# A change to a kernel

A Trainium2 kernel in raw Bass. Each change is traced through the code before it is run; then its result is given, and at the end why.

## The inputs

From the reference program:

~~~python
D_MODEL = 2048
BATCH = 1
SEQ = 256
DEPTH = 1
MIX_WIDTH = D_MODEL
DIFF_WIDTH = MIX_WIDTH // 2
MLA_WIDTH = MIX_WIDTH - DIFF_WIDTH
DIFF_HEAD_DIM = 64
DIFF_V_DIM = 2 * DIFF_HEAD_DIM
DIFF_HEADS = DIFF_WIDTH // DIFF_V_DIM
DIFF_ROT_DIM = DIFF_HEAD_DIM // 4
ROPE_THETA = 500000.0
LAMBDA_INIT_STD = 0.1
MLA_V_DIM = 128
MLA_HEADS = MLA_WIDTH // MLA_V_DIM
MLA_NOPE_DIM = 128
MLA_ROPE_DIM = 64
MLA_ROPE_THETA = 10000.0
Q_LORA_RANK = D_MODEL // 4
KV_LORA_RANK = D_MODEL // 8
D_FF = 4 * D_MODEL
Q_BLOCK = 128
NORM_EPS = 1e-6
N_MOD = 6
DIFF_Q_COLS = DIFF_HEADS * 2 * DIFF_HEAD_DIM
DIFF_K_COLS = DIFF_HEADS * 2 * DIFF_HEAD_DIM
DIFF_V_COLS = DIFF_HEADS * DIFF_V_DIM
IN_COLS = DIFF_Q_COLS + DIFF_K_COLS + DIFF_V_COLS + Q_LORA_RANK + KV_LORA_RANK + MLA_ROPE_DIM
FOX_HEADS = 8
FOX_HEAD_DIM = 128
FOX_WIDTH = FOX_HEADS * FOX_HEAD_DIM
NSA_HEADS = 8
NSA_KV_GROUPS = 2
NSA_HPG = NSA_HEADS // NSA_KV_GROUPS
NSA_QK_DIM = 192
NSA_V_DIM = 128
CMP_BLOCK = 32
def setup_inputs(seed=0):
    out = dict(first_inputs(seed))
    for name, value in second_inputs(seed + 1).items():
        if name != "x":
            out[name + "_2"] = value
    return out
def setup_inputs(seed=0):
    import zlib
    import numpy as np
    out = dict(_drawn_inputs(seed))
    spreads = {}
    factors = {'g_norm_mix': 8.0,
     'lambda_q1': 200.0,
     'lambda_k1': 64.0,
     'lambda_q2': 8.0,
     'lambda_k2': 8.0,
     'g_diff_sub': 6.597,
     'g_q_a': 8.0,
     'g_kv_a': 8.0,
     'g_norm_ffn': 3.283,
     'norm_attn_2': 5.527,
     'fox_f_bias_2': 64.0,
     'fox_q_gain_2': 8.0,
     'fox_k_gain_2': 8.0,
     'nsa_q_gain_2': 8.0,
     'nsa_kc_gain_2': 8.0,
     'nsa_ks_gain_2': 8.0,
     'nsa_kw_gain_2': 8.0,
     'cmp_pe_k_2': 8.0,
     'cmp_pe_v_2': 42.794,
     'norm_ffn_2': 4.033}
    for name, (base, spread) in spreads.items():
        noise = np.random.default_rng([zlib.crc32(name.encode()), seed]).standard_normal(out[name].shape)
        drawn = base * np.exp(spread * noise) if base else spread * noise
        out[name] = __import__('jax').numpy.asarray(drawn.astype(out[name].dtype))
    for name, factor in factors.items():
        out[name] = (out[name] * factor).astype(out[name].dtype)
    return out
~~~

## The kernel

This version passes the check below. Parts that the changes do not touch are left out, as marked.

~~~python
from contextlib import ExitStack
import numpy as np
import concourse.bass as bass
from concourse import mybir
F32 = mybir.dt.float32
F32R = mybir.dt.float32r
I32 = mybir.dt.int32
U8 = mybir.dt.uint8
ACT = mybir.ActivationFunctionType
ALU = mybir.AluOpType
AX = mybir.AxisListType.X
P = 128
D = 2048
KD = D // P
T = 256
NT = T // P
CW = 512
RING = 4
# ... lines 19 to 25 left out
QH = 192
# ... lines 27 to 31 left out
FOX_W = 1024
# ... lines 33 to 38 left out
GROUPS, HPG = 2, 4
CMP, STRIDE, NB, HID = 32, 16, 15, 256
# ... lines 41 to 46 left out
GATE_M, GATE_F = 3, 5
FOX_FIRST, FOX_STEP = 5, 4
# ... lines 49 to 58 stand in the diff
CMP_SCORES = (26, 27, 28, 29)
CMP_LOADS = 10
# ... lines 61 to 67 left out
class At:
    def __init__(self, k, m=0, i=0):
        self.k, self.m, self.i = k, m, i
    def __add__(self, d):
        return At(self.k + d, self.m, self.i)
    def times(self, f, base=0):
        return At(self.k * f + base, self.m * f, self.i)
    def slot(self, ring):
        assert self.m % ring == 0
        return self.k % ring
    def round(self, ring):
        return At(self.k // ring, self.m // ring, self.i)
    def val(self, d=0):
        return self.i * self.m + (self.k + d) if self.m else self.k + d
    def known(self):
        return self.m == 0
class Counts:
    def __init__(self):
        self.load = self.half = self.acc = 0
# ... lines 87 to 107 left out
def build(nc, A, out):
    ctx = ExitStack()
    with ctx:
        sems = {}
        def S(name):
            if name not in sems:
                sems[name] = ctx.enter_context(nc.semaphore(name))
            return sems[name]
        def sb(name, shape, dt=F32):
            return ctx.enter_context(nc.sbuf_tensor(name, shape, dt))
        ident = sb("ident", [P, P])
        upper = sb("upper", [P, P])
        ones = sb("ones", [P, P])
        vecA = sb("vecA", [P, P])
        vecB = sb("vecB", [P, 72])
        modT = sb("modT", [P, 96])
        gmod = sb("gmod", [P, 2 * KD])
# ... lines 125 to 130 stand in the diff
        sind = sb("sind", [P, NT, 8])
        dist = sb("dist", [P, CAUSAL])
        cmask = sb("cmask", [P, CAUSAL])
        fbias = sb("fbias", [P, HEADS])
        mxs = sb("mxs", [P, 64])
        sums = sb("sums", [P, 64])
        rcp = sb("rcp", [P, 64])
        x = sb("x_residual", [P, NT, D])
        raw = sb("w_raw", [P, RING, 4, CW])
# ... lines 140 to 153 left out
        c_wide = place("c_wide", [P, KD, 32], F32, 44)
        ada_rows = [place(f"ada_rows{g}", [P, CW], F32, 46 + 2 * g) for g in range(2)]
        lams = place("lams", [P, 4, 64], F32, 40)
        rowsA = place("rowsA", [P, P], F32, 16)
        rowsB = place("rowsB", [96, P], F32, 16.5)
# ... lines 159 to 164 left out
        xs = place("xs", [P, NT, D], F32, 20)
# ... lines 166 to 262 left out
        tp_both = ctx.enter_context(nc.psum_tensor("tp", [P, 2, CW], F32))
        sc_both = ctx.enter_context(nc.psum_tensor("sc", [P, 2, CW], F32))
        tp = [tp_both[:, b, :] for b in range(2)]
        sc = [sc_both[:, b, :] for b in range(2)]
# ... lines 267 to 282 left out
        at = 0
# ... lines 284 to 290 left out
        NROWS = at
        SMALL = 7 + len(row) + 4 + 4
# ... lines 293 to 300 left out
            return slice(lo, lo + 64), qbT[lo:lo + 64, h:h + 2, :], lamb[lo:lo + 64, 9:10]
# ... lines 302 to 314 stand in the diff
                    first_load[nth, q] = at
                    at += 1
                if q in FIRST_MACS[nth]:
                    first_mac[nth, q] = at
                    at += 1
            for j in range(FIRST_TILES[name] // 2):
                first_at[nth, j] = FIRST_ORDER.index((nth, j)) if nth < 2 else first_end[-1] + j
            first_end.append(first_at[nth, FIRST_TILES[name] // 2 - 1] + 1)
        FIRST_HALVES, FIRST_LOADS = first_end[-1], at
        FIRST_RUN = FIRST_ORDER + tuple((nth, j) for nth in range(2, len(FIRST)) for j in range(FIRST_TILES[FIRST[nth][0]] // 2))
        def first_part(nth):
            name, col = FIRST[nth]
# ... lines 327 to 338 left out
        at = 0
        for nth, (kind, c) in enumerate(MERGE):
            merge_first[kind, c], merge_nth[kind, c] = at, nth
# ... lines 342 to 349 stand in the diff
            return L.round(RING).times(16).val(16 + 16 * more)
        hi_done, lo_done, half_used = S("hi_done"), S("lo_done"), S("half_used")
        acc_free = [S(f"acc_free{b}") for b in range(2)]
        tp_full = [S(f"tp_full{b}") for b in range(2)]
        tp_free = [S(f"tp_free{b}") for b in range(2)]
        class Ring:
            def __init__(self, sp):
                self.sp, self.last = sp, []
            def __call__(self, L, dst, src, freed_by, count):
                if len(self.last) == RING:
                    sem, value = self.last.pop(0)
                    self.sp.wait_ge(sem, value.val())
                self.last.append((freed_by, count))
                self.sp.dma_start(dst, src).then_inc(raw_loaded[L.slot(RING)], 16)
# ... lines 364 to 367 left out
        def load_chunk(ring, w, row0, col, width, nk, h, L, between=None):
# ... lines 369 to 394 left out
        def act_halves(act, nk, width, h, L, after=None, where=(), done=0):
# ... lines 396 to 402 left out
        def dve_halves(dve, nk, width, h, L, after=None, where=(), mac=None, done=0):
# ... lines 404 to 437 left out
        def pe_halves(pe, nk, width, h, a, st_hi, st_lo, before=None, after=None, lo_there=None, first_tile=None, done=0):
# ... lines 439 to 450 left out
        def pe_transposes(pe, use, blocks):
            b, r = use.slot(2), use.round(2)
            if not r.known() or r.k:
                pe.wait_ge(tp_free[b], r.val())
# ... lines 455 to 457 left out
            last.then_inc(tp_full[b], 1)
        def uses_before(upto, b):
            return (upto + 1 - b) // 2
        def tp_wait(eng, use):
            eng.wait_ge(tp_full[use.slot(2)], use.round(2).val(1))
            return tp[use.slot(2)], tp_free[use.slot(2)]
        wide_full, wide_free = S("wide_full"), [S(f"wide_free{b}") for b in range(2)]
        def tail_bank(eng, use, u):
            if u % 4 < 2:
                return tp_wait(eng, At(use + 2 * (u // 4) + u % 4))
# ... lines 468 to 471 left out
        def _(sp):
            n = Counts()
            ring = Ring(sp)
            mac_done = S("mac_done")
            macs_so_far = 0
            def ada(m, L):
                group, k = ADA_ORDER[m.k // KD], At(m.k % KD, m.m, m.i)
# ... lines 479 to 489 stand in the diff
                done = At(n.half + first_at[nth, min(2 * q + 2, nk // 2) - 1] + 1)
                if name == "w_in":
                    src = A[name][0][CW * q:CW * q + P * k, col:col + width].rearrange("(k p) n -> p k n", p=P)
                    ring(L, raw[:, L.slot(RING), 0:k, 0:width], src, lo_done, done)
                    return
                w, size, lo, count = {"q_rope": (A["w_q_b"], QH, P, HEADS), "q_nope": (A["w_q_b"], QH, 0, 4),
                                      "k_nope": (A["w_kv_b"], T, 0, 4), "v": (A["w_kv_b"], T, P, 4)}[name]
                src = w[0].rearrange("(k p) (h d) -> p k h d", p=P, d=size)[:, :, col:col + count, lo:lo + CW // count]
                dst = raw[:, L.slot(RING), 0:k, :].rearrange("p k (h d) -> p k h d", h=count)
                ring(L, dst[:, 0], src[:, 0], lo_done, done)
                for row in range(1, k):
                    sp.dma_start(dst[:, row], src[:, row]).then_inc(raw_loaded[L.slot(RING)], 16)
            def weights(w, chunks, nk, row0=0, col0=0, uniform=None, widths={}, macs=0, macs_at_end=False):
# ... lines 503 to 517 left out
                macs_so_far += macs * chunks
            def gate_bias(position, nth):
                group = ADA_ORDER[position]
                sp.wait_ge(S("gate_zero"), nth)
                sp.dma_start(acc_ada[position][0:1, :],
                             A["b_ada"][0][group * D:(group + 1) * D].rearrange("(r c) -> r c", r=1)).then_inc(
                                 S("gate_bias"), 16)
# ... lines 525 to 534 stand in the diff
                    ada_side(macs_so_far)
                    macs_so_far += 1
            for nth in range(len(FIRST)):
                if nth == 2:
                    gate_bias(GATE_M, 1)
                for q in range(-(-FIRST_TILES[FIRST[nth][0]] // 4)):
                    if (nth, q) not in FRONT_WEIGHTS.values():
# ... lines 542 to 569 left out
            for kind, c in MERGE:
                w, col = {"gate_a": (w2, GA0), "gate_b": (w2, GB0), "up_a": (A["w_up_fox_2"][0], 0),
# ... lines 572 to 612 left out
        def _(pool):
            link = Chain(pool, S("pool_order"))
            link(nc.gpsimd.memset(rowsB[:], 0.0))
            pool.sem_inc(S("tables_made"), 1)
            link(nc.gpsimd.memset(ident[:], 0.0))
            nc.gpsimd.affine_select(out=ident[:], in_=ident[:], pattern=[[-1, P]], compare_op=ALU.not_equal, fill=1.0,
                                    base=0, channel_multiplier=1).then_inc(S("tables_made"), 1)
# ... lines 620 to 627 left out
            last.then_inc(S("tables_made"), 1)
# ... lines 629 to 632 left out
            for lo, width, base in ((0, P, 0), (P, T, P)):
                for tile, fill in ((dist, NEG), (cmask, -NEG)):
                    last = nc.gpsimd.affine_select(out=tile[:, lo:lo + width], in_=tile[:, lo:lo + width],
                                                   pattern=[[-1, width]], compare_op=ALU.is_ge, fill=fill, base=base,
# ... lines 637 to 643 stand in the diff
            pool.wait_ge(S("cmp_in"), 1)
            link(nc.gpsimd.iota(distc[:], pattern=[[P, NT], [-STRIDE, NB]], base=1 - CMP, channel_multiplier=1,
# ... lines 646 to 653 left out
        def _(act):
            n = Counts()
            link = Chain(act, S("act_order"))
            act.dma_start(rowsA[0:96, :], A["b_ada"][0].rearrange("(r c) -> r c", c=P)).then_inc(S("rowsA_loaded"), 16)
            act.dma_start(rowsA[96:112, :], A["c"][0].rearrange("(r c) -> r c", c=P)).then_inc(S("rowsA_loaded"), 16)
            act.dma_start(rowsA[112:128, :], A["g_norm_mix"][0].rearrange("(r c) -> r c", c=P)).then_inc(
                S("rowsA_loaded"), 16)
            act.wait_ge(S("vec_made"), 1)
            nc.scalar.activation(stat[:, 0:16], vecA[:, 96:112], ACT.Sigmoid).then_inc(S("c_sigmoid"), 1)
            for t, vec in enumerate(("lambda_q1", "lambda_k1", "lambda_q2", "lambda_k2")):
                act.dma_start(lams[:, t, :], A[vec].partition_broadcast(P).rearrange("p a b -> p (a b)")).then_inc(
                    S("small_loaded"), 16)
            act.dma_start(fbias[:], A["fox_f_bias_2"].partition_broadcast(P).rearrange("p a b -> p (a b)")).then_inc(
# ... lines 667 to 699 left out
            def scaled(tag, chunks):
                for c in chunks:
                    cols = slice(c * CW, (c + 1) * CW)
# ... lines 703 to 709 left out
            def norm_under(tag, squares, made, piece):
                def after(j):
                    if j == 0:
                        nc.scalar.activation(stat[:, 15:16], ident[:, 0:1], ACT.Sqrt)
                    elif j == 1:
                        squares()
                        norm(tag)
                        act.wait_ge(S("mod_made"), made)
                        piece(0)
                        piece(1)
                    else:
                        piece(j)
                        if j == 2:
                            scaled(tag, range(2, 4))
# ... lines 724 to 730 stand in the diff
                        k = 2 * p + kk
                        last = nc.scalar.activation(
                            ttmp[p % 2][:, kk, :], bank[:, kk * T:(kk + 1) * T], ACT.Identity if shift is not None else ACT.Copy,
                            scale=scale[:, k:k + 1], **({"bias": shift[:, k:k + 1]} if shift is not None else {}))
                    last.then_inc(free, 1)
                return piece
# ... lines 737 to 790 left out
            def gained_hi(tag, first_use, gain0):
                def piece(p):
                    bank, _ = tp_wait(act, At(first_use + p))
# ... lines 794 to 798 left out
                return piece
            for c in range(4):
# ... lines 801 to 815 stand in the diff
                for t in range(NT):
                    if name in ("q_nope", "k_nope"):
                        to = (qnT if name == "q_nope" else knT)[:, col + 2 * t:col + 2 * t + 2, :].rearrange("p a b -> p (a b)")
                    elif name == "w_in":
                        to = proj[:, t, col:col + width]
                    else:
                        to = q_rope[:, t, :] if name == "q_rope" else v_tok[:, t, P * col:P * col + CW]
                    nc.scalar.activation(to, acc[nth % 2][:, t, 0:width], ACT.Copy,
                                         scale=MLA_SCALE if name == "q_nope" else 1.0).then_inc(acc_free[nth % 2], 1)
            def heads_turned(u, dst, pair, scale):
                bank, free = tp_wait(act, At(use + u))
# ... lines 827 to 835 left out
            def latent_hi(u, k0, name):
                bank, _ = tp_wait(act, At(use + u))
# ... lines 838 to 842 left out
            def head_step(g):
                h = head_at(g, 4)
                if h is not None:
                    act.wait_ge(S("diff_max"), h + 1)
                    for c in range(2):
                        for t in range(NT):
                            k = 4 * h + 2 * c + t
                            last = nc.scalar.activation(pd[h % 2][:, c, t, :], sc[c][:, t * T:(t + 1) * T], ACT.Exp,
                                                        bias=mxs[:, k:k + 1], accum_out=sums[:, k:k + 1])
                    last.then_inc(S("diff_exp"), 1)
                h = head_at(g, 8)
                if h is not None:
                    bank, free = tp_wait(act, At(use + TURN_USE[h]))
                    if h >= 2:
                        tp_wait(act, At(use + VALUE_USE[h - 2]))
# ... lines 858 to 872 left out
                nc.scalar.activation(q, v, ACT.Sqrt).then_inc(S("o_std"), 1)
# ... lines 874 to 880 stand in the diff
                        act.wait_ge(S("angles_reduced"), 1)
# ... lines 882 to 955 left out
            for i in range(HEADS + 1):
                if i < HEADS:
                    act.wait_ge(S("mla_max"), i + 1)
                    for t in range(NT):
                        k = 2 * i + t
                        last = nc.scalar.activation(pm[i % 2][:, t, :], acc[(i + 1) % 2][:, 0, t * T:(t + 1) * T], ACT.Exp,
                                                    bias=mxs[:, 32 + k:33 + k], accum_out=sums[:, 32 + k:33 + k])
# ... lines 963 to 991 left out
            def last_squares():
# ... lines 993 to 1013 left out
            ffc = 0
# ... lines 1015 to 1022 stand in the diff
                def during_ff2(j):
# ... lines 1024 to 1027 left out
                    elif j == 4 and part == 1:
                        act.wait_ge(S("f_made"), 16)
                        for c in range(4):
                            act.dma_start(gfin[c][:], A["g_final"][c * CW:(c + 1) * CW].partition_broadcast(P)).then_inc(
# ... lines 1032 to 1076 left out
            def square_part(j):
                if 2 <= j < 6:
# ... lines 1079 to 1081 left out
                    t, cols = j % 2, slice((j - 2) // 2 * FOX_W, ((j - 2) // 2 + 1) * FOX_W)
# ... lines 1083 to 1348 left out
            for g, size in enumerate(GRP2):
# ... lines 1350 to 1393 left out
                for s in range(2):
# ... lines 1395 to 1402 left out
                    for at, (pair, is_seven, h0) in enumerate(order):
                        h, L = At(n.half + h0), At(n.load + at)
                        block = raw[:, L.slot(RING)]
                        if not is_seven:
                            for j in range(2):
                                split_hi(act, h + j, L, j, w_hi[:, (h + j).slot(RING)], block[:, 2 * j:2 * j + 2, :])
                                after(h0 + j)
                                if last and h0 + j in (halves - 3, halves - 2):
                                    nth, to, halves_gone = ((0, 0, 1), (1, 2, 3))[h0 + j == halves - 2]
# ... lines 1412 to 1432 left out
        def _(dve):
# ... lines 1434 to 1438 left out
            def scaled(tag, chunks):
                for c in chunks:
                    cols = slice(c * CW, (c + 1) * CW)
                    V.tensor_scalar(xs[:, 1, cols], x[:, 1, cols], stat[:, 7:8], None, ALU.mult).then_inc(
                        S(tag + "_xs1"), 1)
            def norm(tag, between=None):
                dve.wait_ge(S(tag + "_sumsq"), 4)
                token_sums(stat[:, 0:2], 0)
                V.tensor_scalar(stat[:, 2:4], stat[:, 0:2], 1.0 / D, EPS, ALU.mult, ALU.add).then_inc(S(tag + "_var"), 1)
# ... lines 1448 to 1453 left out
            def norm_under(tag, drain, scale, piece):
                def after(j):
                    if j == 0:
                        drain()
                    elif j == 1:
                        norm(tag, scale)
                        scaled(tag, range(2, 4))
                        piece(0)
                        piece(1)
                    else:
                        piece(j)
                return after
            bank, free = tp_wait(dve, At(0))
            V.tensor_copy(vecA[:], bank[:, 0:P]).then_inc(free, 1)
            dve.wait_ge(free, 1)
# ... lines 1469 to 1474 stand in the diff
                position, k = m.k // KD, At(m.k % KD, m.m, m.i)
                a = acc_ada[position]
                dve.wait_ge(raw_loaded[L.slot(RING)], raw_there(L))
                w = raw[:, L.slot(RING)].rearrange("p a b -> p (a b)")
# ... lines 1479 to 1481 left out
                if k.known() and k.k == 0 and position not in (GATE_M, GATE_F):
                    V.tensor_scalar(a[:], w, c_k, None, ALU.mult).then_inc(S("mac_done"), 1)
                else:
                    dve.wait_ge(S("mac_done"), m.val())
                    V.scalar_tensor_tensor(a[:], w, c_k, a[:], ALU.mult, ALU.add).then_inc(S("mac_done"), 1)
            def mod_column(g, use):
                bank, free = tp_wait(dve, At(use))
                link(V.tensor_tensor(modT[:, g * KD:(g + 1) * KD], bank[:, 0:KD], vecA[:, g * KD:(g + 1) * KD], ALU.add))
                dve.sem_inc(free, 1)
# ... lines 1491 to 1516 stand in the diff
            bank, free = tp_wait(dve, At(2))
# ... lines 1518 to 1524 stand in the diff
                    link(V.tensor_tensor(lams[:, 2, :], lams[:, 2, :], lams[:, 3, :], ALU.mult))
                    V.tensor_reduce(lamb[:, 0:1], lams[:, 0, :], AX, ALU.add)
                    V.tensor_reduce(lamb[:, 1:2], lams[:, 2, :], AX, ALU.add).then_inc(S("lambda_dots"), 1)
                elif j == 7:
                    dve.wait_ge(S("lambda_exp"), 1)
                    dve.wait_ge(tp_free[0], 2)
# ... lines 1531 to 1536 left out
            def angles(q):
                turn = (0.25, 0.0)[q]
                link(V.tensor_scalar(angk[:, q], ang[:, 1], float(1 / (2 * np.pi)), turn, ALU.mult, ALU.add))
                link(V.tensor_scalar(angk[:, q], angk[:, q], ROUND, None, ALU.add))
                link(V.tensor_scalar(angk[:, q], angk[:, q], ROUND, None, ALU.subtract))
                link(V.scalar_tensor_tensor(angr[:, q], angk[:, q], -PI2[0], ang[:, 1], ALU.mult, ALU.add))
                link(V.scalar_tensor_tensor(angr[:, q], angk[:, q], -PI2[1], angr[:, q], ALU.mult, ALU.add))
                link(V.scalar_tensor_tensor(angr[:, q], angk[:, q], -PI2[2], angr[:, q], ALU.mult, ALU.add))
                if turn:
                    link(V.tensor_scalar(angr[:, q], angr[:, q], float(np.pi / 2), None, ALU.add))
                link(V.tensor_scalar(angr[:, q], angr[:, q], PI_IN, -PI_IN, ALU.min, ALU.max))
            def positions():
                dve.wait_ge(S("small_loaded"), 16 * SMALL)
                link(V.tensor_copy(pos_f[:], pos_i[:]))
                dve.wait_ge(S("tables_made"), 3)
                for t in range(NT):
                    link(V.tensor_scalar(ang[:, 1, t, :], inv[:], pos_f[:, t:t + 1], None, ALU.mult))
            def split_sbuf(src, hi, lo, done):
                link(V.tensor_copy(hi, src))
# ... lines 1556 to 1562 stand in the diff
                return piece
            def split_piece(src, hi, lo, tag):
# ... lines 1565 to 1612 left out
            def copy_out(dst, nk, widths={}, rstd=None):
                nh, half0, acc0 = -(-nk // 2), n.half, n.acc
                def drain(c):
# ... lines 1616 to 1618 left out
                    to, bank = dst[:, 1, bass.ds(c.times(CW).val(), w)], acc[a.slot(2)][:, 1, 0:w]
# ... lines 1620 to 1624 left out
            def gained_lo(tag, first_use, gain0):
                def piece(p):
# ... lines 1627 to 1633 left out
                    last.then_inc(tp_free[u.slot(2)], 1)
# ... lines 1635 to 1650 left out
            def rope_part(nth):
                col = first_part(nth)[1]
# ... lines 1653 to 1663 stand in the diff
                                ALU.mult, ALU.add).then_inc(S("lat_var"), 1)
            def latent_scaled(k, lo, width):
# ... lines 1666 to 1671 left out
            def latent_lo(u, k0, name, nth):
# ... lines 1673 to 1679 left out
                last.then_inc(tp_free[at.slot(2)], 1)
# ... lines 1681 to 1691 left out
            def head_step(g):
# ... lines 1693 to 1712 left out
                if h is not None:
                    bank, free = tp_wait(dve, At(use + VALUE_USE[h]))
# ... lines 1715 to 1719 left out
                    dve.wait_ge(free, at.round(2).val(1))
                    dve.sem_inc(S("diff_o"), 1)
# ... lines 1722 to 1731 stand in the diff
                    lambdas(3)
                elif g == 15:
# ... lines 1734 to 1762 left out
                head_step(g)
                if g == 69:
# ... lines 1765 to 1772 stand in the diff
                first_step(g)
                if (j % 2 == 1 or nk == 2) and (nth, j // 2) in first_mac:
                    mac(At(macs_so_far), At(n.load + first_mac[nth, j // 2]))
                    macs_so_far += 1
            first_use = use
# ... lines 1778 to 1826 left out
            def add_gated(nk, ready, gate):
                nh, half0, acc0 = nk // 2, n.half, n.acc
                def drain(c):
# ... lines 1830 to 1833 left out
                    cols = bass.ds(c.times(CW).val(), CW)
# ... lines 1835 to 1850 left out
            def last_x1():
                a, cols = At(n.acc - 1), slice(3 * CW, D)
                used = a.round(2).times(2).k
                for t in range(NT):
# ... lines 1855 to 1858 left out
                    V.tensor_tensor(gtmp[t][:], acc[a.slot(2)][:, t, :], gate_m[:, cols], ALU.mult).then_inc(
                        acc_free[a.slot(2)], 1)
                    dve.wait_ge(acc_free[a.slot(2)], used + t + 1)
                    V.tensor_tensor(x[:, t, cols], x[:, t, cols], gtmp[t][:], ALU.add).then_inc(S("x1_last"), 1)
            def ff_scale():
# ... lines 1864 to 1874 left out
            def f_lo_out(c):
                r, cols = c + ffc, bass.ds(c.times(4).val(), 4)
                dve.wait_ge(S("f_hi_done"), r.val(1))
                V.tensor_tensor(f_lo[:, cols, :], hid[:], f_hi[:, cols, :].bitcast(F32), ALU.subtract).then_inc(
# ... lines 1879 to 1885 stand in the diff
                n.acc -= 8
# ... lines 1887 to 1895 left out
                def gained(c):
                    dve.wait_ge(S("gfin_loaded"), 64)
                    dve.wait_ge(S("fin_sumsq"), c + 1)
                    cols = slice(c * CW, (c + 1) * CW)
# ... lines 1900 to 1940 left out
            def finish_x3(j):
                if 2 <= j < 6:
                    t, cols = j % 2, slice((j - 2) // 2 * (D // 2), ((j - 2) // 2 + 1) * (D // 2))
# ... lines 1944 to 2386 left out
            for g, size in enumerate(GRP2):
# ... lines 2388 to 2412 left out
                def gate_and_up(j, first, forms=False):
# ... lines 2414 to 2424 left out
                    def during_up(k):
                        if k == 3 and forms:
                            dve.wait_ge(S("forms_copied"), j.times(2).val(2 * seven_before))
                            nth = bass.ds((j + -1).val(), 1)
                            if j.known() and j.val() > 4:
                                of, hi, to = f_sums[:], sf_more[0][:], sf_more[1][:]
                            else:
                                of, hi, to = f_sums[:].unsqueeze(1), sf_hi[:, nth, :, :], sf_lo[:, nth, :, :]
# ... lines 2433 to 2503 left out
        def _(pe):
            n = Counts()
            MM, TR = nc.tensor.matmul, pe_transposes
            pe.wait_ge(S("tables_made"), 2)
# ... lines 2508 to 2531 stand in the diff
                a, u = acc_ada[g], At(use)
                b = u.slot(2)
                pe.wait_ge(tp_free[b], u.round(2).val())
                pe.wait_ge(S("mac_done"), (g + 1) * KD)
                for k in range(KD):
                    last = MM(tp[b][:, k:k + 1], a[:, k * P:(k + 1) * P], ones[:, 0:1], start=True, stop=True)
                last.then_inc(tp_full[b], 1)
            def ada_part(g, use, k0):
                a, u = acc_ada[g], At(use)
                b = u.slot(2)
                if k0 == 0:
                    pe.wait_ge(tp_free[b], u.round(2).val())
                    pe.wait_ge(S("mac_done"), (g + 1) * KD)
                for k in range(k0, k0 + 4):
                    last = MM(tp[b][:, k:k + 1], a[:, k * P:(k + 1) * P], ones[:, 0:1], start=True, stop=True)
                if k0 == KD - 4:
                    last.then_inc(tp_full[b], 1)
            def grid(src, col):
                return [((slice(0, P), slice(kk * T + t * P, kk * T + (t + 1) * P)),
                         src[:, t, col + kk * P:col + (kk + 1) * P]) for kk in range(2) for t in range(NT)]
# ... lines 2552 to 2597 left out
                n.half += nh * chunks
                n.acc += chunks
# ... lines 2600 to 2613 stand in the diff
            def head_step(g):
                h = head_at(g, 5)
                if h is not None:
                    pe.wait_ge(S("diff_probs"), h + 1)
                    TR(pe, At(use + TURN_USE[h]), grid(pd[h % 2][:, 0], 0))
                h = head_at(g, 8)
                if h is not None:
# ... lines 2621 to 2623 left out
                    pe.wait_ge(tp_free[u.slot(2)], u.round(2).val(1))
                    pe.wait_ge(tp_free[at.slot(2)], at.round(2).val())
# ... lines 2626 to 2630 left out
                    last.then_inc(tp_full[at.slot(2)], 1)
# ... lines 2632 to 2662 left out
            def turned_half(h, b, j, nk, c_h, c_l):
                pe.wait_ge(lo_done, h.val(1))
                slot = h.slot(RING)
                for head in range(4):
                    cols, dst = slice(head * P, (head + 1) * P), acc[b][:, head // 2, head % 2 * T:(head % 2 + 1) * T]
                    for kt in range(2 * j, 2 * j + 2):
                        for n_th, (w, moving) in enumerate(((w_hi, c_h), (w_lo, c_h), (w_hi, c_l))):
                            last = MM(dst, w[:, slot, kt - 2 * j, cols], moving[:, kt, :],
# ... lines 2671 to 2678 stand in the diff
                st_hi, st_lo = ((h_hi, h_lo) if name == "w_in" else (c_hi, c_lo) if name[0] == "q" else
                                (c_hi[:, 4:6, :], c_lo[:, 4:6, :]))
# ... lines 2681 to 2684 left out
                elif g in (64, 65, 70):
                    u = At(use + {64: 17, 65: 18, 70: 24}[g])
                    pe.wait_ge(tp_free[u.slot(2)], u.round(2).val(1))
                if name in ("q_nope", "k_nope"):
# ... lines 2689 to 2700 stand in the diff
            use += 28
            def tail_turn(u, blocks):
                if u % 4 < 2:
                    TR(pe, At(use + 2 * (u // 4) + u % 4), blocks)
# ... lines 2705 to 3210 left out
~~~

## The check

Each version is built for the chip and then run in the instruction-level simulator with its race detector on. The run must end, and the outputs must be finite and agree with the reference within bounds. A version can fail by a data race, a semaphore race, a deadlock, NaN or inf, wrong values, a read of memory that it has not written, or a refusal by the build. The simulator fills memory that was never written with NaN and refuses most reads of bytes that still belong to an earlier tile.

## Change 1, to the kernel above

~~~diff
--- before.py
+++ after.py
@@ -49,10 +49,12 @@
 RAW_FIRST = 38
 FIRST = (("w_in", 0), ("w_in", 1024), ("w_in", 2048), ("w_in", 512), ("w_in", 1536), ("w_in", 3072), ("w_in", 2560),
          ("w_in", 3584), ("q_rope", 0), ("q_nope", 0), ("q_nope", 4), ("k_nope", 0), ("k_nope", 4), ("v", 0), ("v", 4))
-FIRST_MACS = 2 * ((2, 3),) + 6 * ((0, 1, 2, 3),) + ((0,), (0,), (0,), (), (0,), (), ())
-FIRST_ORDER = tuple((nth, j) for side in range(2) for nth in range(2) for j in range(4 * side, 4 * side + 4))
-FRONT_WEIGHTS = {0: (0, 0), 3: (0, 1), 8: (1, 0), 12: (1, 1)}
-FRONT_ADA = {0: (1,), 1: (1,), 2: (2,), 3: (1,), 4: (2,), 5: (1,), 6: (2,), 7: (5,)}
+FIRST_MACS = 2 * ((3,),) + 6 * ((0, 1, 2, 3),) + ((0,), (0,), (0,), (0,), (0,), (0,), ())
+SIDES, SIDE_LOADS = 4, 8
+FIRST_ORDER = tuple((nth, j) for side in range(SIDES) for nth in range(2) for j in (2 * side, 2 * side + 1))
+FRONT_WEIGHTS = {10 * side + at: (nth, side) for side in range(SIDES - 1) for nth, at in ((0, 0), (1, 4))}
+FRONT_ADA = (1, 2, 2, 2)
+MIX_USE = (3, 4, 6, 7, 9, 10, 11, 12)
 FIRST_TILES = {"w_in": KD, "q_rope": 4, "q_nope": 4, "k_nope": 2, "v": 2}
 HEAD_AT = (30, 33, 36, 39, 53, 56, 59, 62)
 UNIT_FIRST, UNIT_STEP = 28, 2
@@ -125,6 +127,7 @@
         cT = sb("cT", [P, KD])
         stat = sb("stat", [P, 16])
         lamb = sb("lamb", [P, 12])
+        both_k = sb("both_k", [P, 2])
         cosm = sb("cosm", [P, NT, 32])
         sinm = sb("sinm", [P, NT, 32])
         cosd = sb("cosd", [P, NT, 8])
@@ -302,13 +305,14 @@
         def fox_unit(g, lag):
             u, rest = divmod(g - FOX_FIRST - lag, FOX_STEP)
             return u if rest == 0 and 0 <= u < HEADS else None
-        first_load, first_mac, ada_load = {}, {}, list(range(KD))
-        for at in range(KD + len(FRONT_WEIGHTS)):
+        first_load, first_mac, ada_load = {}, {}, list(range(SIDE_LOADS))
+        FRONT_LOADS = (SIDES - 1) * SIDE_LOADS + len(FRONT_WEIGHTS)
+        for at in range(FRONT_LOADS):
             if at in FRONT_WEIGHTS:
                 first_load[FRONT_WEIGHTS[at]] = at
             else:
-                ada_load.append(KD + at)
-        at, first_at, first_end = KD + len(FRONT_WEIGHTS), {}, []
+                ada_load.append(SIDE_LOADS + at)
+        at, first_at, first_end = FRONT_LOADS, {}, []
         for nth, (name, col) in enumerate(FIRST):
             for q in range(-(-FIRST_TILES[name] // 4)):
                 if (nth, q) not in first_load:
@@ -342,8 +346,9 @@
             at += MERGE_HALVES[kind]
         MERGE_ALL, MERGE_RUN = at, at + 2 * CMP_LOADS
         raw_loaded = [S(f"raw_loaded{r}") for r in range(RING)]
-        more_rows = {KD + first_load[nth, 0]: FIRST_TILES[name] - 1 for nth, (name, col) in enumerate(FIRST)
+        more_rows = {SIDE_LOADS + first_load[nth, 0]: FIRST_TILES[name] - 1 for nth, (name, col) in enumerate(FIRST)
                      if name != "w_in"}
+        more_rows.update((L, 1) for L in ada_load)
         def raw_there(L):
             more = sum(count for l, count in more_rows.items()
                        if l % RING == L.slot(RING) and (not L.known() or l <= L.k))
@@ -479,11 +484,13 @@
                 src = A["w_ada"][0][bass.ds(k.times(P).val(), P), group * D:(group + 1) * D]
                 ring(L, raw[:, L.slot(RING)].rearrange("p a b -> p (a b)"), src, mac_done, m + 1)
             def ada_side(m):
-                side, k = m // KD, m % KD
-                L, half = At(ada_load[m]), D // 2
-                src = A["w_ada"][0][k * P:(k + 1) * P, 0:2 * D].rearrange("p (s c) -> p s c", s=2)
-                ring(L, raw[:, L.slot(RING)].rearrange("p (s a) b -> p s (a b)", s=2),
-                     src[:, :, side * half:(side + 1) * half], mac_done, At(m + 1))
+                side, k = m // SIDE_LOADS, m % SIDE_LOADS
+                L = At(ada_load[m])
+                src = A["w_ada"][0][2 * k * P:2 * (k + 1) * P, 0:2 * D].rearrange("(k p) (s c) -> p k s c", p=P, s=2)
+                dst = raw[:, L.slot(RING)].rearrange("p (k s) c -> p k s c", k=2)
+                cols = slice(side * CW, (side + 1) * CW)
+                ring(L, dst[:, 0], src[:, 0, :, cols], mac_done, At(m + 1))
+                sp.dma_start(dst[:, 1], src[:, 1, :, cols]).then_inc(raw_loaded[L.slot(RING)], 16)
             def first_weights(nth, q):
                 name, col, width, nk = first_part(nth)
                 L, k = At(n.load + first_load[nth, q]), min(4, nk - 4 * q)
@@ -525,10 +532,10 @@
             for m in range(RING):
                 ada_side(m)
             sp.dma_start(x[:], A["x"][0].rearrange("(t p) d -> p t d", p=P)).then_inc(S("x_loaded"), 16)
-            for m in range(RING, KD):
+            for m in range(RING, SIDE_LOADS):
                 ada_side(m)
-            n.load, macs_so_far = KD, KD
-            for at in range(KD + len(FRONT_WEIGHTS)):
+            n.load, macs_so_far = SIDE_LOADS, SIDE_LOADS
+            for at in range(FRONT_LOADS):
                 if at in FRONT_WEIGHTS:
                     first_weights(*FRONT_WEIGHTS[at])
                 else:
@@ -637,7 +644,7 @@
                                                    channel_multiplier=1)
                     link(last)
             pool.sem_inc(S("tables_made"), 1)
-            pool.wait_ge(S("mod_made"), 2)
+            pool.wait_ge(S("mod_made"), SIDES)
             nc.gpsimd.memset(acc_ada[GATE_M][:], 0.0).then_inc(S("gate_zero"), 1)
             pool.wait_ge(S("mla_pv"), HEADS)
             nc.gpsimd.memset(acc_ada[GATE_F][:], 0.0).then_inc(S("gate_zero"), 1)
@@ -724,7 +731,7 @@
                 return after
             def modulated(tag, first_use, scale, shift):
                 def piece(p):
-                    bank, free = tp_wait(act, At(first_use + p))
+                    bank, free = tp_wait(act, At(first_use[p]))
                     if p >= 2:
                         act.wait_ge(S(tag + "_ready"), p - 1)
                     for kk in range(2):
@@ -801,15 +808,15 @@
                 chunk_squares("mix", c)
             norm("mix")
             scaled("mix", range(2, 4))
-            n.load = KD
+            n.load = SIDE_LOADS
             use = 3
             w7 = {7: IN1 - 7 * CW}
-            mix_piece = modulated("mix", use, gmod[:, 0:KD], modT[:, 0:KD])
+            mix_piece = modulated("mix", MIX_USE, gmod[:, 0:KD], modT[:, 0:KD])
             def first_mix(j):
-                if j % 4 == 0:
-                    act.wait_ge(S("mod_made"), 1 + j // 4)
+                if j % 2 == 0:
+                    act.wait_ge(S("mod_made"), 1 + j // 2)
                 mix_piece(j)
-            use += 8
+            use += 10
             def drained(nth):
                 name, col, width, nk = first_part(nth)
                 act.wait_ge(half_used, n.half + first_end[nth])
@@ -874,7 +881,7 @@
             def first_step(g):
                 if g < 16 and FIRST_RUN[g][0] == 0:
                     first_mix(FIRST_RUN[g][1])
-                if g in (14, 20, 28, 36, 44, 52, 60):
+                if g in (15, 20, 28, 36, 44, 52, 60):
                     drained((g - 12) // 8)
                 elif g in (12, 13):
                     if g == 12:
@@ -1015,8 +1022,8 @@
             for part in range(2):
                 ff_use, ff_half = use + 8 * (part == 0), n.half
                 weights(8, KD, second_parts, late=f_hi_out, macs=0 if part else 2, leave_last=True, macs_at_end=part == 0,
-                        first=norm_under("ff", last_squares, 3,
-                                         modulated("ff", use, gmod[:, KD:2 * KD], modT[:, 3 * KD:4 * KD]))
+                        first=norm_under("ff", last_squares, SIDES + 1,
+                                         modulated("ff", range(use, use + 8), gmod[:, KD:2 * KD], modT[:, 3 * KD:4 * KD]))
                         if part == 0 else None)
                 n.acc -= 8
                 use = ff_use
@@ -1469,6 +1476,8 @@
             dve.sem_inc(S("vec_made"), 1)
             dve.wait_ge(S("c_sigmoid"), 1)
             link(V.tensor_tensor(cT[:], stat[:, 0:16], vecA[:, 96:112], ALU.mult))
+            dve.wait_ge(S("tables_made"), 2)
+            V.tensor_tensor(both_k[:], ident[:, 0:64:32], ident[:, 64:P:32], ALU.add)
             V.tensor_copy(c_wide[:], cT[:].unsqueeze(2).to_broadcast([P, KD, 32])).then_inc(S("front_made"), 1)
             macs_so_far = 0
             def mac(m, L):
@@ -1491,26 +1500,21 @@
             def norm_scale(k, m, g):
                 link(V.scalar_tensor_tensor(gmod[:, k * KD:(k + 1) * KD], modT[:, m:m + KD], 1.0, g, ALU.add, ALU.mult))
                 dve.sem_inc(S("mod_made"), 1)
-            def rows_out(side):
-                dve.wait_ge(S("mac_done"), (side + 1) * KD)
-                V.tensor_copy(ada_rows[side][:], sc[side]).then_inc(S("front_made"), 1)
             def side_made(side):
-                rows_out(side)
-                if side:
+                dve.wait_ge(S("mac_done"), (side + 1) * SIDE_LOADS)
+                V.tensor_copy(ada_rows[side % 2][:], sc[side % 2]).then_inc(S("front_made"), 1)
+                if side == SIDES - 1:
                     dve.wait_ge(S("scale_sums"), 1)
                     bank, free = sc[0], None
                 else:
-                    bank, free = tp_wait(dve, At(1))
-                sums_of = bank[:, 0:KD].rearrange("p (i s j) -> p s i j", s=2, j=2)
-                for g in range(2):
-                    cols = slice(g * KD + 8 * side, g * KD + 8 * side + 8)
-                    to, bias = [v[:, cols].rearrange("p (j i) -> p i j", j=2) for v in (modT, vecA)]
-                    link(V.tensor_tensor(to, sums_of[:, g], bias, ALU.add))
+                    bank, free = tp_wait(dve, At((1, 5, 8)[side]))
+                to, bias = [v[:, 0:2 * KD].rearrange("p (s k) -> p s k", s=2)[:, :, 4 * side:4 * side + 4] for v in (modT, vecA)]
+                link(V.tensor_tensor(to, bank[:, 0:8].rearrange("p (i s) -> p s i", s=2), bias, ALU.add))
                 if free:
                     dve.sem_inc(free, 1)
-                cols = slice(8 * side, 8 * side + 8)
-                link(V.scalar_tensor_tensor(gmod[:, cols], modT[:, KD + 8 * side:KD + 8 * side + 8], 1.0,
-                                            vecA[:, 112 + 8 * side:120 + 8 * side], ALU.add, ALU.mult))
+                cols = slice(4 * side, 4 * side + 4)
+                link(V.scalar_tensor_tensor(gmod[:, cols], modT[:, KD + 4 * side:KD + 4 * side + 4], 1.0,
+                                            vecA[:, 112 + 4 * side:116 + 4 * side], ALU.add, ALU.mult))
                 dve.sem_inc(S("mod_made"), 1)
             norm("mix")
             scaled("mix", range(2, 4))
@@ -1518,7 +1522,7 @@
             V.tensor_copy(vecB[:, 0:NROWS], bank[:, 0:NROWS]).then_inc(free, 1)
             side_made(0)
             macs_so_far = 2 * KD
-            n.load = KD
+            n.load = SIDE_LOADS
             def lambdas(j):
                 if j == 3:
                     link(V.tensor_tensor(lams[:, 0, :], lams[:, 0, :], lams[:, 1, :], ALU.mult))
@@ -1556,7 +1560,7 @@
                 V.tensor_tensor(lo, src, hi.bitcast(F32), ALU.subtract).then_inc(done, 1)
             def modulated(tag, first_use):
                 def piece(p):
-                    u = At(first_use + p)
+                    u = At(first_use[p])
                     dve.wait_ge(tp_free[u.slot(2)], u.round(2).val(1))
                     split_sbuf(ttmp[p % 2][:], h_hi[:, 2 * p:2 * p + 2, :], h_lo[:, 2 * p:2 * p + 2, :],
                                S(tag + "_ready"))
@@ -1653,11 +1657,10 @@
                 dve.wait_ge(acc_free[nth % 2], 2 * (nth // 2) + 2)
                 rope(proj[:, :, col:col + CW].rearrange("p t (h d) -> p t h d", d=64), ROPE_D // 2, cosd, sind, 8, rt)
                 dve.sem_inc(S("diff_roped"), 1)
-            use = 3
-            mix_piece = modulated("mix", use)
+            mix_piece = modulated("mix", MIX_USE)
             def first_mix(j):
                 mix_piece(j)
-            use += 8
+            use = 13
             def latent_variance(k, width):
                 dve.wait_ge(S("lat_squares"), k + 1)
                 V.tensor_scalar(stat[:, 2 * k:2 * k + 2], sums[:, 32 + 2 * k:34 + 2 * k], 1.0 / width, EPS,
@@ -1722,10 +1725,10 @@
             def first_step(g):
                 if g < 16 and FIRST_RUN[g][0] == 0:
                     first_mix(FIRST_RUN[g][1])
-                elif g == 4:
+                elif g == 2:
                     positions()
-                elif g in (5, 6):
-                    angles(g - 5)
+                elif g in (3, 6):
+                    angles(g // 6)
                     if g == 6:
                         dve.sem_inc(S("angles_reduced"), 1)
                 elif g == 7:
@@ -1765,8 +1768,8 @@
                     latent_lo(24, 4, "g_kv_a", 3)
             for g, (nth, j) in enumerate(FIRST_RUN):
                 name, col, width, nk = first_part(nth)
-                if g == 8:
-                    side_made(1)
+                if g in (4, 8, 12):
+                    side_made(g // 4)
                 h, L = At(n.half + g), At(n.load + first_load[nth, j // 2])
                 hi, lo, src = half_places(h, L, j % 2, 2, width)
                 split_lo(dve, h, lo, src, hi)
@@ -1879,7 +1882,7 @@
                     S("f_made"), 1)
             for part in range(2):
                 ff_use = use + 8 * (part == 0)
-                during_ff1 = (norm_under("ff", last_x1, ff_scale, modulated("ff", use))
+                during_ff1 = (norm_under("ff", last_x1, ff_scale, modulated("ff", range(use, use + 8)))
                               if part == 0 else lambda j: x_drain(At(3)) if j == 1 else None)
                 weights(8, KD, square_drain, late=f_lo_out, macs=0 if part else 2, leave_last=True, first=during_ff1,
                         macs_at_end=part == 0)
@@ -2508,24 +2511,23 @@
             pe.wait_ge(S("rowsA_loaded"), 48)
             TR(pe, At(0), [((slice(0, P), slice(0, P)), rowsA[:])])
             def ada_mac(m):
-                side, k, L = m // KD, m % KD, ada_load[m]
-                pe.wait_ge(raw_loaded[L % RING], 16 * (L // RING) + 16)
+                side, k, L = m // SIDE_LOADS, m % SIDE_LOADS, ada_load[m]
+                pe.wait_ge(raw_loaded[L % RING], raw_there(At(L)))
                 for j in range(4):
-                    last = MM(sc[side][32 * j:32 * j + 32, :], c_wide[:, k, :], raw[:, L % RING, j, :],
-                              start=k == 0, stop=k == KD - 1)
+                    last = MM(sc[side % 2][32 * j:32 * j + 32, :], c_wide[:, 2 * k + j // 2, :], raw[:, L % RING, j, :],
+                              start=k == 0, stop=k == SIDE_LOADS - 1)
                 last.then_inc(S("mac_done"), 1)
-            def ada_columns(g, bank):
-                pe.wait_ge(S("front_made"), g + 2)
+            def ada_columns(side, bank):
+                pe.wait_ge(S("front_made"), side + 2)
                 for i in range(4):
-                    last = MM(bank[:, 4 * i:4 * i + 4], ada_rows[g][:, i * P:(i + 1) * P], ident[:, 0:P:32],
+                    last = MM(bank[:, 2 * i:2 * i + 2], ada_rows[side % 2][:, i * P:(i + 1) * P], both_k[:],
                               start=True, stop=True)
                 return last
             pe.wait_ge(S("front_made"), 1)
-            for m in range(KD):
+            for m in range(SIDE_LOADS):
                 ada_mac(m)
-                if m == 10:
-                    pe.wait_ge(S("small_loaded"), 16 * SMALL)
-                    TR(pe, At(2), [((slice(0, P), slice(0, NROWS)), rowsB[0:NROWS, :])])
+            pe.wait_ge(S("small_loaded"), 16 * SMALL)
+            TR(pe, At(2), [((slice(0, P), slice(0, NROWS)), rowsB[0:NROWS, :])])
             ada_columns(0, tp[1]).then_inc(tp_full[1], 1)
             pe.wait_ge(S("tables_made"), 4)
             def ada_sum(g, use):
@@ -2600,14 +2602,14 @@
             def mix_turn(p):
                 for t in range(NT):
                     pe.wait_ge(S(f"mix_xs{t}"), p // 2 + 1)
-                TR(pe, At(3 + p), grid(xs, 2 * p * P))
-            macs_so_far = KD
+                TR(pe, At(MIX_USE[p]), grid(xs, 2 * p * P))
+            macs_so_far = SIDE_LOADS
             def ada_macs(count):
                 nonlocal macs_so_far
                 for _ in range(count):
                     ada_mac(macs_so_far)
                     macs_so_far += 1
-            use = 11
+            use = 13
             def turn_heads(u, col, part):
                 pe.wait_ge(S("diff_roped"), part)
                 TR(pe, At(use + u), grid(proj, col))
@@ -2671,8 +2673,8 @@
                                       start=kt == 0 and n_th == 0 and head % 2 == 0,
                                       stop=kt == nk - 1 and n_th == 2 and head % 2 == 1)
                 last.then_inc(half_used, 1)
+            mix_turn(0)
             mix_turn(1)
-            mix_turn(0)
             ada_macs(1)
             for g, (nth, j) in enumerate(FIRST_RUN):
                 name, col, width, nk = first_part(nth)
@@ -2689,12 +2691,20 @@
                     turned_half(At(n.half + g), nth % 2, j, nk, st_hi, st_lo)
                 else:
                     pe_half(pe, At(n.half + g), nth % 2, j, nk, width, st_hi, st_lo)
-                if nth == 0 and j < 6:
-                    mix_turn(j + 2)
-                if g < 8:
-                    ada_macs(FRONT_ADA[g][0])
-                    if g == 7:
-                        ada_columns(1, sc[0]).then_inc(S("scale_sums"), 1)
+                if g < 4 * (SIDES - 1):
+                    ada_macs(FRONT_ADA[g % 4])
+                    if g % 4 == 3:
+                        side = g // 4 + 1
+                        if side == SIDES - 1:
+                            ada_columns(side, sc[0]).then_inc(S("scale_sums"), 1)
+                        else:
+                            u = At((1, 5, 8)[side])
+                            pe.wait_ge(tp_free[u.slot(2)], u.round(2).val())
+                            ada_columns(side, tp[u.slot(2)]).then_inc(tp_full[u.slot(2)], 1)
+                        for p in (2 * side, 2 * side + 1):
+                            mix_turn(p)
+                        if side < SIDES - 1:
+                            ada_macs(1)
                 first_step(g)
             n.half += FIRST_HALVES
             n.acc += len(FIRST)
~~~

### Trace

1. Hunks in order.
 - Constants: `FIRST_MACS`, `SIDES`=4, `SIDE_LOADS`=8, the order of halves, `FRONT_WEIGHTS`, `FRONT_ADA`, `MIX_USE`.
 - New SBUF `both_k` [P,2].
 - Load tables: `FRONT_LOADS`, `ada_load`, and `more_rows` gaining one extra DMA per side load.
 - sp: `ada_side` now issues two DMAs into `raw`; loop bounds change.
 - pool: waits `mod_made` 4.
 - act: `modulated` indexes a tuple, `first_mix` waits per 2 pieces, `use` += 10, `drained(0)` moves to g=15, ff waits `mod_made` 5.
 - dve: `both_k` made, `side_made` runs for four sides, `use`=13, positions/angles move.
 - pe: `ada_mac`, `ada_columns`, TR of use 2, mix turns and side macs rescheduled.

2. Layout of one side load. `src` is `"(k p) (s c) -> p k s c"`, rows 2kP to 2(k+1)P; `dst` is `"p (k s) c -> p k s c"`, so raw index j = 2·kk+s. `ada_mac` multiplies by `c_wide[:, 2 * k + j // 2, :]`, which is contraction tile 2k+kk, and writes quadrant 32j. Rows 0 and 64 hold s=0, rows 32 and 96 hold s=1. `both_k` column 0 is ident columns 0+64, column 1 is 32+96. `ada_columns` therefore sums the right rows. Bank column 2i+s meets `"p (i s) -> p s i"`, and the target `4 * side + i` within s·KD equals channel block (side·512+128i)/128. Shapes are [P,2,4] on all three operands, with one PSUM input.

3. Is `both_k` ready and legal? DVE waits `tables_made` 2, which is the `affine_select` of `ident`. Both inputs start at partition 0. The write precedes the `c_wide` copy that increments `front_made`; PE reads only after `front_made` >= 2, reached by a still later DVE copy behind a `mac_done` wait. Closed.

4. `first_mm` over sc. Side 2 reuses sc[0], side 3 reuses sc[1]. Each quadrant's first matmul has `start=k == 0`; the Trainium skill's PSUM page says it clears the bank only on the quadrants written, so the four column groups do not wipe each other. Reuse: m=16 is issued after `ada_columns(1, ...)`, which waited `front_made` 3, past the side-0 copy (2). m=24 follows the wait for 4, past the side-1 copy (3). `ada_columns(3, sc[0])` waits for 5, past the side-2 copy (4). `ada_rows[side % 2]` is rewritten only after DVE waited the `tp_full` of the columns that read it: use 1 before side 2, use 5 before side 3.

5. Semaphore values of raw. Slot 0: L=0 and L=4 give 32 each, then L=8 (weights 0,0) gives 16, total 80. `raw_there(8)`: round 2 gives 32+16, plus two extra rows 32, equals 80. L=9 (m=8), slot 1: loads 1, 5, 9 give 96; formula 32+16+48 = 96. A full count is waited in each case, as the DMA page of the Trainium skill requires. The second DMA follows the ring's wait on the same issuer, so overwriting is guarded too.

6. Load order. at: 0 W00, 1-3 m8-10, 4 W10, 5-9 m11-15, 10 W01, 11-13 m16-18, 14 W11, 15-19 m19-23, 20 W02, 21-23 m24-26, 24 W12, 25-29 m27-31. `ada_load` has 8+24 = 32 entries. PE runs m8, half 0, m9, half 1, m10, m11, half 2, m12, m13, half 3, m14, m15, columns, turns, m16; a block is 1+2+2+2 plus 1 = 8 macs.

 Can it deadlock? m11 sits behind W10, which needs `lo_done` 2; half 1 already needs that. m14 needs W10 freed, `lo_done` 4, needed by half 3. W01 needs m12. m19 sits behind W11, needing `lo_done` 6, and half 5 precedes it. m30 needs `lo_done` 12; DVE splits h=11 before blocking at g=12 on `mac_done` 32. The last block closes the same way.

7. tp uses. Bank 1: 1,3,5,7,9,11. Bank 0: 0,2,4,6,8,10,12. `MIX_USE` plus (1,5,8) and 0,2 covers 0..12 once. PE at g=3: use 5 waits `tp_free[1]` 2 (uses 1, 3); use 6 waits bank 0 at 3 (use 4, act piece 1); use 7 waits bank 1 at 3, given by DVE's `dve.sem_inc(free, 1)` in `side_made(1)`. g=7: use 8 waits 4, needing act piece 2, which needs `mod_made` 2; DVE gave that at g=4. Use 10 waits 5, from `side_made(2)`. g=11: uses 11 and 12 wait for pieces 4 and 5. No cycle. Each free is ordered behind the previous one by the wait before refill. All three engines end at `use` 13, and 13 has the parity of 11.

8. Act and DVE turns. FIRST_RUN has nth 0 at g=0,1,4,5,8,9,12,13; act's `1 + j // 2` asks for mod_made 2 at g=4, 3 at 8, 4 at 12, matching `side_made(g // 4)` at DVE's top of the same g. DVE's `elif` steps g=2, 3, 6, 7, 15 all have nth 1, so none is shadowed by `first_mix`; `g // 6` gives 0 then 1. `angles_reduced` rises at g=6, before act's wait in its g=12 branch or later.

9. `drained(0)` at g=15 waits `first_end[0]`: (0,7) has index 13, so 14 halves. PE reaches half 13 without that drain, and half 16 is the first to need acc[0] again. Closed.

10. Later macs. FIRST_MACS sums to 2+24+6 = 32, as before (4+24+4). The first DVE mac (m=32) comes at g=13, after DVE waited `mac_done` 32, so the two incrementing engines are ordered. Total loads: 8+30+R−2 = 36+R, the former 16+20+R, so later slots keep alignment. m47 slips from g=39 to g=43 and m63 from g=71 to g=72; the lines in PE's `first_step` that might consume these groups are left out.

11. sp's `gate_bias` at nth 2 waits for pool, which waits mod_made 4 (DVE g=12). Everything that needs, up to m31, is loaded earlier. Later, one `norm_scale` raises mod_made to 5, matching `SIDES + 1`.

12. `c_wide` and `ada_rows` (44 to 50 KiB) now live until g=11 or 12. Anything laid over them is left out; act's `drained(0)` writes come after half 13, past those reads. `both_k` adds 8 bytes.

13. Weighing: no printed line gives a fault. The remaining doubt is the unseen placement and unseen consumers of position 2 and 3. The riskiest new access is the reuse of sc[0]/sc[1] by sides 2 and 3, closed by `pe.wait_ge(S("front_made"), side + 2)`. The forecast is that the check is passed.

Verdict before the run: it passes the check (chance of passing: 83 in 100).

### Result

The version passed the check. It also gave the right result on a Trainium2 chip.

## Why change 1 passed

A near version deadlocked:

~~~text
DeadlockException: Deadlock detected!
simulate(): machine quiescent with 47 timeline(s) still parked — deadlock:
  core 0 I-1423: parked on SemWait { wait: SyncWait { sync_type: semaphore, id: 126, ant_name: Some("mod_made"), wait_mode: sem_ge_imm, wait_value: Some(4), wait_reg: None }, receive_overhead_ns: 35 }
  core 0 I-152: parked on SemWait { wait: SyncWait { sync_type: semaphore, id: 105, ant_name: Some("lo_done"), wait_mode: sem_ge_imm, wait_value: Some(12), wait_reg: None }, receive_overhead_ns: 0 }
[cut]
~~~

From that version to this one:

~~~diff
--- before.py
+++ after.py
@@ -50,5 +50,5 @@
 FIRST = (("w_in", 0), ("w_in", 1024), ("w_in", 2048), ("w_in", 512), ("w_in", 1536), ("w_in", 3072), ("w_in", 2560),
          ("w_in", 3584), ("q_rope", 0), ("q_nope", 0), ("q_nope", 4), ("k_nope", 0), ("k_nope", 4), ("v", 0), ("v", 4))
-FIRST_MACS = 2 * ((2, 3),) + 6 * ((0, 1, 2, 3),) + ((0,), (0,), (0,), (), (0,), (), ())
+FIRST_MACS = 2 * ((3,),) + 6 * ((0, 1, 2, 3),) + ((0,), (0,), (0,), (0,), (0,), (0,), ())
 SIDES, SIDE_LOADS = 4, 8
 FIRST_ORDER = tuple((nth, j) for side in range(SIDES) for nth in range(2) for j in (2 * side, 2 * side + 1))
~~~

The easiest place to break is the first DVE mac against the ring order. `FIRST_MACS` now opens with `2 * ((3,),)`. So `first_mac[0, 3]` is 31, load 39, and DVE meets it at g=13, after splitting half 11.

The near version had `2 * ((2, 3),)`. (0, 2) is already a front load, so `first_mac[0, 2]` took 30, load 38, and DVE met it at g=9. There `dve.wait_ge(raw_loaded[L.slot(RING)], raw_there(L))` stops DVE with ten halves split. sp issues in program order: the load at 28 (L=36, m30) reuses the slot of W12 (L=32), whose `done` is `first_at[1, 5] + 1` = 12. That is the printed `lo_done` wait of 12. sp cannot reach load 38, and DVE cannot reach half 11: a cycle.

`mod_made` then stays at 3, because `side_made(3)` stands at g=12. The parked wait for 4 is likely the pool's or act's; the message does not name the engine.

The rule comes from the code: a consumer that also frees ring slots must not wait for a load queued behind a slot that it has yet to free. The message fits.

The trace in hindsight. The forecast was right. Step 6 decided it: its load order, and "m30 needs `lo_done` 12; DVE splits h=11 before blocking at g=12", name the very wait on which the near version parked. Step 10 placed m=32 at g=13, but used that only to order the increments of `mac_done`; load 39 was never set against the slots DVE must free first. Step 13 called the `sc` reuse riskiest, whereas the near version broke in the ring.

Step 12 rested on left-out placement, and steps 10 and 11 on left-out consumers and `norm_scale` calls. The passing run settles those for the simulator, and the stated chip result agrees there.

To carry over. When loads are reordered in a ring whose slots are freed by the engine that also consumes extra loads, check for each such wait that every slot release needed by earlier queued loads precedes it on that engine.
